# A change to a kernel

A Trainium2 kernel in raw Bass. Each change is traced through the code before it is run; then its result is given, and at the end why.

## The inputs

From the reference program:

~~~python
D_MODEL = 1024
BATCH = 1
SEQ = 256
DEPTH = 2
CHUNK = 64
HEAD_DIM = 64
A_Q_HEADS = 6
A_KV_HEADS = 2
A_GROUP = A_Q_HEADS // A_KV_HEADS
A_WINDOW = 128
A_PREV = A_WINDOW // CHUNK - 1
B_GROUPS = 4
B_BLOCK = 128
C_HEADS = 6
C_PREV = 8
C_REL_CLIP = 256
C_REL_SIZE = CHUNK + C_REL_CLIP
A_WIDTH = A_Q_HEADS * HEAD_DIM
A_KV_WIDTH = A_KV_HEADS * HEAD_DIM
B_WIDTH = B_GROUPS * HEAD_DIM
C_WIDTH = C_HEADS * HEAD_DIM
MIX_WIDTH = A_WIDTH + B_WIDTH + C_WIDTH
_A_END = A_WIDTH + 2 * A_KV_WIDTH
_B_END = _A_END + 2 * B_WIDTH
IN_SPLITS = [A_WIDTH, A_WIDTH + A_KV_WIDTH, _A_END, _A_END + B_WIDTH, _B_END, _B_END + C_WIDTH, _B_END + 2 * C_WIDTH]
IN_WIDTH = _B_END + 3 * C_WIDTH
D_FF = 2816
N_EXPERTS = 8
TOP_K = 2
D_FF_EXPERT = 3584
N_DENSE = (DEPTH + 1) // 2
N_MOE = DEPTH // 2
EPS = 1e-6
NEG_INF = -1e30
kernel_name = 'hybrid_chunk_causal_head_groups_moe'
_drawn_inputs = setup_inputs
def setup_inputs(seed: int = 0) -> dict:
    key = jax.random.key(seed)
    ks = jax.random.split(key, 24)
    def nrm(k, shape, scale):
        return jax.random.normal(k, shape, jnp.float32) * scale
    return {
        'x': nrm(ks[0], (BATCH, SEQ, D_MODEL), 1.0),
        'g_mix': 1.0 + nrm(ks[1], (DEPTH, D_MODEL), 0.02),
        'w_in': nrm(ks[2], (DEPTH, D_MODEL, IN_WIDTH), D_MODEL ** -0.5),
        'qn_a': 1.0 + nrm(ks[3], (DEPTH, HEAD_DIM), 0.02),
        'kn_a': 1.0 + nrm(ks[4], (DEPTH, HEAD_DIM), 0.02),
        'sinks_a': nrm(ks[5], (DEPTH, A_Q_HEADS), 1.0),
        'ln_b_g': 1.0 + nrm(ks[6], (DEPTH, B_WIDTH), 0.02),
        'ln_b_b': nrm(ks[7], (DEPTH, B_WIDTH), 0.02),
        'w_s': nrm(ks[8], (DEPTH, B_GROUPS, B_BLOCK, B_BLOCK), B_BLOCK ** -0.5),
        'b_s': 1.0 + nrm(ks[9], (DEPTH, B_GROUPS, B_BLOCK), 0.1),
        'qn_c': 1.0 + nrm(ks[10], (DEPTH, HEAD_DIM), 0.02),
        'kn_c': 1.0 + nrm(ks[11], (DEPTH, HEAD_DIM), 0.02),
        'rel_bias_c': nrm(ks[12], (DEPTH, C_HEADS, C_REL_SIZE), 0.5),
        'g_out': 1.0 + nrm(ks[13], (DEPTH, MIX_WIDTH), 0.02),
        'w_out': nrm(ks[14], (DEPTH, MIX_WIDTH, D_MODEL), MIX_WIDTH ** -0.5),
        'g_ffn': 1.0 + nrm(ks[15], (DEPTH, D_MODEL), 0.02),
        'w_gate_d': nrm(ks[16], (N_DENSE, D_MODEL, D_FF), D_MODEL ** -0.5),
        'w_up_d': nrm(ks[17], (N_DENSE, D_MODEL, D_FF), D_MODEL ** -0.5),
        'w_down_d': nrm(ks[18], (N_DENSE, D_FF, D_MODEL), D_FF ** -0.5),
        'w_router': nrm(ks[19], (N_MOE, D_MODEL, N_EXPERTS), D_MODEL ** -0.5),
        'w_gate_e': nrm(ks[20], (N_MOE, N_EXPERTS, D_MODEL, D_FF_EXPERT), D_MODEL ** -0.5),
        'w_up_e': nrm(ks[21], (N_MOE, N_EXPERTS, D_MODEL, D_FF_EXPERT), D_MODEL ** -0.5),
        'w_down_e': nrm(ks[22], (N_MOE, N_EXPERTS, D_FF_EXPERT, D_MODEL), D_FF_EXPERT ** -0.5),
    }
def setup_inputs(seed=0):
    import zlib
    import numpy as np
    out = dict(_drawn_inputs(seed))
    spreads = {}
    factors = {'qn_a': 3.198,
     'kn_a': 2.995,
     'ln_b_g': 4.859,
     'ln_b_b': 4.976,
     'qn_c': 3.123,
     'kn_c': 3.328,
     'sinks_a': 50.184}
    for name, (base, spread) in spreads.items():
        noise = np.random.default_rng([zlib.crc32(name.encode()), seed]).standard_normal(out[name].shape)
        drawn = base * np.exp(spread * noise) if base else spread * noise
        out[name] = jnp.asarray(drawn.astype(out[name].dtype))
    for name, factor in factors.items():
        out[name] = (out[name] * factor).astype(out[name].dtype)
    return out
~~~

## The kernel

This version passes the check below. Parts that the changes do not touch are left out, as marked.

~~~python
from contextlib import ExitStack
import concourse.bass as bass
from concourse import mybir
F32 = mybir.dt.float32
F32R = mybir.dt.float32r
I32 = mybir.dt.int32
U32 = mybir.dt.uint32
ALU = mybir.AluOpType
ACT = mybir.ActivationFunctionType
AX_X = mybir.AxisListType.X
P = 128
TILES = 2
D = 1024
KD = D // P
CHUNK = 64
HEAD = 64
AQ, AKV, BG, CH = 6, 2, 4, 6
COL_AQ, COL_AK, COL_AV = 0, 384, 512
COL_BU, COL_BV = 640, 896
COL_CQ, COL_CK, COL_CV = 1152, 1536, 1920
IN_WIDTH = 2304
IN_BANKS = 2
# ... lines 23 to 26 left out
EXPERTS = 8
# ... lines 28 to 33 left out
SLOT = 2048
RAW = 6
SPLIT = 3
NARROW = SLOT // KD
IN_SLOTS = IN_WIDTH // NARROW
OUT_SLOTS = D // NARROW
FF_CHUNKS = DFF // NARROW
FF_SLOTS = 3 * FF_CHUNKS
DENSE_SLOTS = LAYERS * (IN_SLOTS + OUT_SLOTS) + FF_SLOTS
BASE_IN = (0, IN_SLOTS + OUT_SLOTS + FF_SLOTS)
BASE_OUT = (IN_SLOTS, BASE_IN[1] + IN_SLOTS)
# ... lines 45 to 52 left out
ITEMS = EXPERTS + MAX_OVER
SCATTER_BANKS = (7, 6, 4, 5)
MARGIN_AT = 4
LANDING = 16
assert ITEM_SLOTS % RAW == 0 and ITEM_SLOTS % SPLIT == 0
RAW_SHIFT = -BASE_MOE % RAW
SPLIT_SHIFT = -BASE_MOE % SPLIT
def raw_place(j):
    return (j + RAW_SHIFT) % RAW
def split_place(j):
    return (j + SPLIT_SHIFT) % SPLIT
# ... lines 64 to 76 left out
def hybrid_trunk(nc, x, g_mix, w_in, qk_gain, sinks, ln_g, ln_b, w_s, b_s, rel, g_out, w_out, g_ffn,
                 w_gate_d, w_up_d, w_down_d, w_router, w_gate_e, w_up_e, w_down_e, out):
    ctx = ExitStack()
    with ctx:
# ... lines 81 to 84 left out
        ps = ctx.enter_context(nc.psum_tensor("ps", [P, 8, 512], F32))
        raw = sb("raw", [P, RAW, SLOT])
        high = sb("high", [P, SPLIT, SLOT], F32R)
        low = sb("low", [P, SPLIT, SLOT], F32R)
        xr = sb("xr", [P, TILES, D])
        hn = sb("hn", [P, TILES, D])
        gain = sb("gain", [P, D])
        turned_h = sb("turned_h", [P, TILES * D], F32R)
        turned_l = sb("turned_l", [P, TILES * D], F32R)
        th = turned_h[:, :].rearrange("p (k n) -> p k n", k=KD)
        tl = turned_l[:, :].rearrange("p (k n) -> p k n", k=KD)
        work = sb("work", [P, 20 * P])
# ... lines 97 to 102 stand in the diff
        lnb = sb("lnb", [P, BG * HEAD])
        small = sb("small", [P, 320])
        taken = [0]
        def cols(n):
            taken[0] += n
            assert taken[0] <= 320
            return small[:, taken[0] - n:taken[0]]
        bs = cols(BG)
        qkg = cols(4)
        sink = cols(AQ)
        ss_x = cols(2 * LAYERS * TILES)
# ... lines 114 to 118 left out
        var_b = cols(8)
        rs_b = cols(8)
# ... lines 121 to 123 left out
        esink = cols(12).rearrange("p (n t) -> p n t", t=TILES)
# ... lines 125 to 131 left out
        before = sb("before", [P, P])
        ones = sb("ones", [P, P])
        silu = work[:, 0:512]
        acted = work[:, 512:1024]
        part_h = sb("part_h", [P, 512], F32R)
        part_l = sb("part_l", [P, 512], F32R)
        wr = sb("wr", [P, KD * EXPERTS])
        wr_hl = sb("wr_hl", [P, KD, 2 * EXPERTS], F32R)
        logitsT = sb("logitsT", [2 * EXPERTS, TILES * P])
        stack = sb("stack", [2 * EXPERTS, EXPERTS])
        route = work[:, 2304:2560]
# ... lines 143 to 172 left out
        with nc.sbuf_tensor("proj", [P, TILES, IN_WIDTH], F32) as proj, nc.sbuf_tensor("qkT", [P, 10, TILES * P], F32) as qkT:
# ... lines 174 to 183 left out
        sems("high_ready", "slot_split", "slot_used", "tile0_done")
        sems("x0_loaded", "x1_loaded", "gain_loaded", "param_loaded", "router_loaded")
        sems("const_made", "const_chain", "dist_made", "masked", "ident_r_made", "router_high", "router_split", "qkg_scaled")
        sems("x_squared", "x_ms", "x_rs", "hn_ready", "turned", "turned_high", "turned_ready", "x_updated")
        sems("evac_a", "evac_d", "qk_squared", "qk_sum", "qk_rs", "qk_normed", "pool_chain")
        sems("gelu_done", "b_chain", "b_var", "b_rs", "b_normed", "b_psum", "b_out")
        sems("qk_turned", "qkT_a", "qkT_d", "scored", "score_in", "max_chain", "nm_ready", "p_ready", "esink_ready")
# ... lines 191 to 200 left out
        def _(sp):
# ... lines 202 to 205 left out
            def send(j, to, src):
                if j >= RAW:
                    sp.wait_ge(s["slot_split"], j - RAW + 1)
                sp.dma_start(to(raw_place(j)), src).then_inc(landed[raw_place(j)], LANDING)
            for t in range(TILES):
                sp.dma_start(xr[:, t, :], x[t * P:(t + 1) * P, :]).then_inc(s[f"x{t}_loaded"], LANDING)
# ... lines 212 to 226 left out
            def put(m, i, to, src):
# ... lines 228 to 230 left out
                sp.dma_start(to(raw_place(j)), src).then_inc(landed[raw_place(j)], LANDING)
# ... lines 232 to 270 left out
            sp.wait_ge(s["m_added"], (extra + EXPERTS) * 4 + 1)
            for t in range(TILES):
                sp.dma_start(out[t * P:(t + 1) * P, :], xr[:, t, :]).then_inc(s["x_stored"], LANDING)
            sp.wait_ge(s["x_stored"], TILES * LANDING)
        @block.gpsimd
        def _(pool):
            loads = [0]
            def load_gain(n):
                row = (g_mix, g_out, g_ffn)[n % 3][n // 3]
                pool.dma_start(gain[:, :], row.partition_broadcast(P)).then_inc(s["gain_loaded"], LANDING)
            def load_params(l):
                for to, src in ((relb[:, :, :], rel[l]), (wsT[:, :, :], w_s[l]), (bs, b_s[l]), (qkg, qk_gain[l]),
                                (lng[:, :], ln_g[l].partition_broadcast(P)), (lnb[:, :], ln_b[l].partition_broadcast(P)),
                                (sink, sinks[l].partition_broadcast(P))):
                    pool.dma_start(to, src).then_inc(s["param_loaded"], LANDING)
                    loads[0] += LANDING
                pool.wait_ge(s["param_loaded"], loads[0])
                pool.wait_ge(s["x_rs"], TILES * (2 * l + 1))
                nc.gpsimd.memset(relb[0:CHUNK, :, CHUNK:P], NEG_INF).then_inc(s["masked"], 1)
                nc.gpsimd.memset(relb[0:CHUNK, :, SCORES - CHUNK:SCORES], NEG_INF).then_inc(s["masked"], 1)
                nc.gpsimd.memset(wsT[CHUNK:P, :, 0:CHUNK], 0.0).then_inc(s["masked"], 1)
                pool.wait_ge(s["masked"], 3 * (l + 1))
# ... lines 293 to 310 left out
            pool.dma_start(wr[:, :], w_router).then_inc(s["router_loaded"], LANDING)
# ... lines 312 to 315 left out
            def mean_eps(to, sums, scale):
                nc.gpsimd.tensor_scalar(to, sums, scale, EPS, ALU.mult, ALU.add).then_inc(s["pool_chain"], 1)
# ... lines 318 to 327 left out
            for l in range(LAYERS):
# ... lines 329 to 340 left out
                for cut, squared in ((slice(0, 4), 4), (slice(4, 6), 6)):
                    pool.wait_ge(s["group_squared"], 6 * l + squared)
                    nc.gpsimd.tensor_tensor(ss_g[:, cut], ss_g[:, cut], inv_n[:, cut], ALU.mult).then_inc(s["pool_chain"], 1)
# ... lines 344 to 367 left out
            for v in range(MAX_OVER):
                r(nc.gpsimd.tensor_scalar(pick, over_at, float(v), None, ALU.is_equal))
                r(nc.gpsimd.tensor_tensor(pick, pick, over, ALU.mult))
                both = pick.unsqueeze(1).broadcast_to([P, TILES, EXPERTS])
                for table, less in ((item_rank, float(P)), (item_gate, 0.0)):
                    r(nc.gpsimd.tensor_tensor(picked, table[:, :, 0:EXPERTS], both, ALU.mult))
                    col = table[:, :, EXPERTS + v]
                    sum_experts(col, picked)
                    if less:
                        r(nc.gpsimd.tensor_scalar(col, col, -less, None, ALU.add))
                r(nc.gpsimd.tensor_tensor(picked[:, 0, :], pick, count_up[:, 0:EXPERTS], ALU.mult))
# ... lines 379 to 381 left out
        def _(act):
            at = [0]
            def high_to(m):
                for j in range(at[0], m + 1):
                    act.wait_ge(landed[raw_place(j)], LANDING * landings(j))
                    if j >= SPLIT:
                        act.wait_ge(s["slot_used"], j - SPLIT + 1)
                    nc.scalar.activation(high[:, split_place(j), :], raw[:, raw_place(j), :], ACT.Copy)\
                        .then_inc(s["high_ready"], 1)
                at[0] = max(at[0], m + 1)
            def square_rows(n, need):
                for t in range(TILES):
                    need(t)
                    c = TILES * n + t
                    nc.scalar.activation(work[:, t * D:(t + 1) * D], xr[:, t, :], ACT.Square,
# ... lines 397 to 405 left out
            act.sem_inc(s["evac_a"], IN_BANKS)
            square_rows(0, lambda t: act.wait_ge(s[f"x{t}_loaded"], LANDING))
            act.wait_ge(s["const_made"], 13)
            nc.scalar.activation(ident_r[:, :], ident[:, :], ACT.Copy).then_inc(s["ident_r_made"], 1)
            for l in range(LAYERS):
                base, after = BASE_IN[l], BASE_OUT[l]
                high_to(base + SPLIT - 1)
                for t in range(TILES):
                    turn_high(6 * l + t)
                def exps(n):
                    for t, (lo, hi) in enumerate(((0, P), (P, SCORES))):
                        e = nc.scalar.activation(S[:, n % 6, lo:hi], S[:, n % 6, lo:hi], ACT.Exp,
                                                 bias=nm[:, n, t:t + 1], accum_out=total[:, n, t:t + 1])
                    e.then_inc(s["p_ready"], 1)
                def qk_copy(bank, pair, g, turned):
                    act.wait_ge(s["qk_turned"], 10 * l + turned)
                    nc.scalar.activation(qkT[:, pair:pair + 2, :], ps[:, bank, :].rearrange("p (a n) -> p a n", a=2),
                                         ACT.Copy, scale=qkg[:, g:g + 1]).then_inc(s["qkT_a"], 1)
                def pt_copy(n):
                    act.wait_ge(s["p_turned"], 12 * l + n + 1)
                    if n >= 2:
                        act.wait_ge(s["pv_done"], 12 * l + n - 1)
                    nc.scalar.activation(PT[:, n % 2, :], ps[:, 4 + n % 2, 0:SCORES], ACT.Copy).then_inc(s["PT_a"], 1)
                def both_in(c):
                    act.wait_ge(s["evac_a"], IN_BANKS + IN_SLOTS * l + c + 1)
                    act.wait_ge(s["evac_d"], IN_BANKS + IN_SLOTS * l + c + 1)
                def square_group(g):
                    to, col, width = OUT_GROUPS[g]
                    for t in range(TILES):
# ... lines 435 to 452 stand in the diff
                            nc.scalar.activation(hn[:, t, 0:512], proj[:, t, COL_AQ:COL_AV], ACT.Square)\
                                .then_inc(s["qk_squared"], 1)
                    if c == 2 and l == 0:
# ... lines 456 to 461 stand in the diff
                            nc.scalar.activation(proj[:, t, COL_BU:COL_CQ], proj[:, t, COL_BU:COL_CQ], ACT.Gelu)\
                                .then_inc(s["gelu_done"], 1)
                    if c == 7:
                        both_in(c)
# ... lines 466 to 471 stand in the diff
                pt_copy(2)
                pt_copy(4)
                for n in range(AQ, AQ + CH):
                    if n in (AQ, AQ + 3):
                        act.wait_ge(s["nm_ready"], 3 * l + (2 if n == AQ else 3))
                    exps(n)
                    if n >= AQ + 2 and n % 2 == 0:
                        pt_copy(n - 2)
                    if n == AQ + 3:
                        act.wait_ge(s["b_out"], 4 * (l + 1))
# ... lines 482 to 492 left out
                high_to(after + OUT_SLOTS + SPLIT - 1)
# ... lines 494 to 497 left out
                if l == 0:
                    def ff_silu(c):
                        up = ff_slots(c)[1]
                        for t in range(TILES):
                            act.wait_ge(s["tile0_done" if t == 0 else "slot_used"], up + 1)
                            if c > 0:
                                act.wait_ge(s["ff_acted"], 2 * (c - 1) + t + 1)
                            nc.scalar.activation(silu[:, 256 * t:256 * t + 256], ps[:, t, 0:NARROW], ACT.Silu)\
                                .then_inc(s["ff_silu"], 1)
                    def ff_high(c):
                        for t in range(TILES):
                            act.wait_ge(s["ff_turned"], 2 * c + t + 1)
                            if c > 0:
                                act.wait_ge(s["slot_used"], ff_slots(c - 1)[2] + 1)
                            nc.scalar.activation(part_h[:, 256 * t:256 * t + 256], ps[:, 6 + t, 0:256], ACT.Copy)\
                                .then_inc(s["ff_high"], 1)
                    for c in range(FF_CHUNKS):
                        if c > 0:
                            high_to(ff_slots(c)[0] + SPLIT)
                            ff_high(c - 1)
                        high_to(ff_slots(c)[1] + SPLIT)
                        ff_silu(c)
                    high_to(ff_slots(FF_CHUNKS - 1)[1] + 4)
                    ff_high(FF_CHUNKS - 1)
                    square_rows(2, lambda t: act.wait_ge(s["x_updated"], 8 + 2 * (t + 1)))
            for t in range(TILES):
                nc.scalar.activation(rows_h[:, t, :], hn[:, t, :], ACT.Copy).then_inc(s["rows_high"], 1)
            act.wait_ge(s["logitsT_psum"], 1)
            nc.scalar.activation(logitsT[:, :], ps[0:2 * EXPERTS, 7, 0:TILES * P], ACT.Copy).then_inc(s["logitsT_read"], 1)
            act.wait_ge(s["route_chain"], MARGIN_AT)
            nc.scalar.activation(emargin, margin, ACT.Exp).then_inc(s["emargin_ready"], 1)
# ... lines 529 to 535 left out
            act.wait_ge(s["slot_used"], DENSE_SLOTS + 2)
            nc.scalar.activation(silu, ps[:, 0, :], ACT.Silu).then_inc(s["m_silu"], 1)
            high_to(BASE_MOE + SPLIT - 1)
            def item_body(i, last=False):
                used = lambda m: i * ITEM_SLOTS + (BASE_MOE + m + 1)
                def high_item(m):
                    j = BASE_MOE + m
                    act.wait_ge(landed[raw_place(j)], i * (ITEM_SLOTS // RAW * LANDING) + LANDING * landings(j))
                    act.wait_ge(s["slot_used"], used(m - SPLIT))
# ... lines 545 to 547 left out
                for m in range(SPLIT, slots):
                    if not last and m == step_slots(EX_CHUNKS)[2][1] + SPLIT:
                        act.wait_ge(s["slot_used"], used(m - SPLIT))
# ... lines 551 to 554 left out
                    for k in range(1, EX_CHUNKS + 1):
                        if m == 6 * (k - 1) + 1 + SPLIT and not (last and k == EX_CHUNKS):
                            act.wait_ge(s["slot_used"], used(m - SPLIT))
# ... lines 558 to 567 left out
                if last:
                    act.wait_ge(s["m_turned"], (i + 1) * EX_CHUNKS)
                    nc.scalar.activation(part_h[:, :], ps[:, 6, :], ACT.Copy).then_inc(s["m_part_high"], 1)
                    act.wait_ge(s["slot_used"], used(CLOSE_SLOTS - 1))
# ... lines 572 to 583 left out
        def _(dve):
            at = [0]
            chains = {}
            def link(name, ins):
                chains[name] = chains.get(name, 0) + 1
                ins.then_inc(s[name], 1)
                dve.wait_ge(s[name], chains[name])
# ... lines 591 to 597 left out
            def normed_rows(n, u, gains):
                for t in range(TILES):
                    dve.wait_ge(s["x_rs"], TILES * n + t + 1)
                    dve.wait_ge(s["gain_loaded"], LANDING * gains)
                    c = TILES * n + t
                    nc.vector.scalar_tensor_tensor(hn[:, t, :], xr[:, t, :], rs_x[:, c:c + 1], gain[:, :],
                                                   ALU.mult, ALU.mult).then_inc(s["hn_ready"], 1)
            def turn_low(u, parts=None):
                t = u % TILES
                for q, n in parts or ((0, 2 * u), (1, 2 * u + 1)):
# ... lines 608 to 610 left out
                    nc.vector.tensor_tensor(tl[cut], ps[:, bank, :].rearrange("p (k n) -> p k n", k=4),
                                            th[cut].bitcast(F32), ALU.subtract).then_inc(s["turned_ready"], 1)
            dve.sem_inc(s["evac_d"], IN_BANKS)
# ... lines 614 to 621 left out
            nc.vector.tensor_tensor(stack[:, :], ident[0:2 * EXPERTS, 0:EXPERTS], ident[0:2 * EXPERTS, EXPERTS:2 * EXPERTS],
                                    ALU.add).then_inc(s["stack_made"], 1)
            for l in range(LAYERS):
                base, after = BASE_IN[l], BASE_OUT[l]
# ... lines 626 to 629 left out
                def scale_a():
                    dve.wait_ge(s["qk_rs"], 2 * l + 1)
                    for t in range(TILES):
                        r = rs_q[:, 8 * t:8 * t + 8]
                        for half in range(2):
                            cut = slice(3 * half, 3 * half + 3)
                            q = proj[:, t, COL_AQ + 192 * half:COL_AQ + 192 * half + 192].rearrange("p (h d) -> p h d", d=HEAD)
                            nc.vector.tensor_tensor(paired[:, t, 0:3, half, :], q,
                                                    r[:, cut].unsqueeze(2).broadcast_to([P, 3, HEAD]), ALU.mult)
                        k = proj[:, t, COL_AK:COL_AV].rearrange("p (h d) -> p h d", d=HEAD)
                        nc.vector.tensor_tensor(paired[:, t, 3, :, :], k, r[:, AQ:].unsqueeze(2).broadcast_to([P, AKV, HEAD]),
                                                ALU.mult).then_inc(s["qk_normed"], 1)
                def scale_c():
                    dve.wait_ge(s["qk_rs"], 2 * l + 2)
                    for t in range(TILES):
                        v = proj[:, t, COL_CQ:COL_CV].rearrange("p (h d) -> p h d", d=HEAD)
                        r = rs_q[:, 16 + 12 * t:28 + 12 * t].unsqueeze(2).broadcast_to([P, 2 * CH, HEAD])
                        nc.vector.tensor_tensor(v, v, r, ALU.mult).then_inc(s["qk_normed"], 1)
                bv = proj[:, :, COL_BV:COL_CQ].rearrange("p t (g d) -> p t g d", d=HEAD)
                def sum_squares(first, n):
                    nc.vector.tensor_reduce(ss_q[:, first:first + TILES * n].rearrange("p (t h) -> p t h", t=TILES),
                                            hn[:, :, 0:n * HEAD].rearrange("p t (h d) -> p t h d", d=HEAD),
                                            AX_X, ALU.add).then_inc(s["qk_sum"], 1)
                def qk_copy(bank, pair, g, turned):
                    dve.wait_ge(s["qk_turned"], 10 * l + turned)
                    for a in range(2):
                        i = nc.vector.tensor_scalar(qkT[:, pair + a, :], ps[:, bank, 256 * a:256 * a + 256],
                                                    qkg[:, g + a:g + a + 1], None, ALU.mult)
                    i.then_inc(s["qkT_d"], 1)
                def score_a(h):
                    dve.wait_ge(s["scored"], 12 * l + h + 1)
                    slope = 2.0 ** (-8.0 * (h + 1) / AQ)
                    link("max_chain", nc.vector.scalar_tensor_tensor(S[:, h, :], dist[:, :], -slope, ps[:, 4 + h % 4, 0:SCORES],
                                                                     ALU.mult, ALU.add))
                    nc.vector.tensor_reduce(mx[:, h, 0:1], S[:, h, 0:P], AX_X, ALU.max)
                    nc.vector.tensor_reduce(mx[:, h, 1:2], S[:, h, P:SCORES], AX_X, ALU.max).then_inc(s["score_in"], 1)
                def score_c(h):
                    n = AQ + h
                    dve.wait_ge(s["scored"], 12 * l + n + 1)
                    dve.wait_ge(s["p_turned"], 12 * l + h + 1)
                    for t, (lo, hi) in enumerate(((0, P), (P, SCORES))):
                        i = nc.vector.tensor_tensor_reduce(S[:, h, lo:hi], ps[:, h % 4, lo:hi], relb[:, h, lo:hi], 1.0, -3e38,
                                                           ALU.add, ALU.max, mx[:, n, t:t + 1])
                    i.then_inc(s["score_in"], 1)
                def minus_max(first):
                    dve.wait_ge(s["score_in"], 12 * l + first + 3)
                    nc.vector.tensor_scalar(nm[:, first:first + 3, :], mx[:, first:first + 3, :], -1.0, None, ALU.mult)\
                        .then_inc(s["nm_ready"], 1)
# ... lines 678 to 682 left out
                def weigh(n0, col):
                    dve.wait_ge(s["pv_done"], 12 * l + n0 + 6)
                    for t in range(TILES):
                        v = proj[:, t, col:col + 384].rearrange("p (h d) -> p h d", d=HEAD)
                        r = total[:, n0:n0 + 6, t:t + 1].broadcast_to([P, 6, HEAD])
                        nc.vector.tensor_tensor(v, ps[:, 6 + t, 0:384].rearrange("p (h d) -> p h d", d=HEAD), r, ALU.mult)\
                            .then_inc(s["o_ready"], 1)
                def norm_groups(groups, done):
                    dve.wait_ge(s["group_rs"], 2 * l + done)
                    dve.wait_ge(s["gain_loaded"], LANDING * (3 * l + 2))
                    for t in range(TILES):
                        for g in groups:
                            to, col, width = OUT_GROUPS[g]
                            i = nc.vector.scalar_tensor_tensor(hn[:, t, to:to + width], proj[:, t, col:col + width],
                                                               rs_g[:, TILES * g + t:TILES * g + t + 1], gain[:, to:to + width],
# ... lines 698 to 771 stand in the diff
                score_c(1)
# ... lines 773 to 778 stand in the diff
                link("den_chain", nc.vector.reciprocal(total[:, 0:AQ, :], total[:, 0:AQ, :]))
                weigh(0, COL_AQ)
                score_c(4)
                score_c(5)
                minus_max(AQ + 3)
                pt_copy(7)
                pt_copy(9)
                norm_groups((0, 1), 1)
                dve.wait_ge(s["p_ready"], 12 * (l + 1))
                link("den_chain", nc.vector.reciprocal(total[:, AQ:, :], total[:, AQ:, :]))
                pt_copy(11)
# ... lines 790 to 792 left out
                weigh(AQ, COL_CQ)
# ... lines 794 to 796 left out
                for c in range(OUT_SLOTS):
                    low_to(after + c + SPLIT)
                    for t in range(TILES):
                        dve.wait_ge(s["tile0_done" if t == 0 else "slot_used"], after + c + 1)
                        v = xr[:, t, c * NARROW:(c + 1) * NARROW]
                        nc.vector.tensor_tensor(v, v, ps[:, 4 + 2 * (c % 2) + t, 0:NARROW], ALU.add)\
# ... lines 803 to 806 left out
                if l == 0:
                    def ff_mul(c):
                        up = ff_slots(c)[1]
                        for t in range(TILES):
                            dve.wait_ge(s["tile0_done" if t == 0 else "slot_used"], up + 1)
# ... lines 812 to 814 left out
                            nc.vector.tensor_tensor(acted[:, 256 * t:256 * t + 256], silu[:, 256 * t:256 * t + 256],
                                                    ps[:, t, NARROW:2 * NARROW], ALU.mult).then_inc(s["ff_acted"], 1)
                    def ff_low(c):
                        for t in range(TILES):
                            dve.wait_ge(s["ff_high"], 2 * c + t + 1)
                            nc.vector.tensor_tensor(part_l[:, 256 * t:256 * t + 256], ps[:, 6 + t, 0:256],
                                                    part_h[:, 256 * t:256 * t + 256].bitcast(F32), ALU.subtract)\
                                .then_inc(s["ff_ready"], 1)
                    for c in range(FF_CHUNKS):
                        low_to(ff_slots(c)[1] + SPLIT)
                        ff_mul(c)
                        if c + 1 < FF_CHUNKS:
                            low_to(ff_slots(c + 1)[0] + SPLIT)
# ... lines 828 to 830 left out
                    for t in range(TILES):
                        dve.wait_ge(s["tile0_done" if t == 0 else "slot_used"], BASE_FF + FF_SLOTS)
                        for q in range(2):
                            v = xr[:, t, 512 * q:512 * q + 512]
                            nc.vector.tensor_tensor(v, v, ps[:, 2 + 2 * t + q, :], ALU.add).then_inc(s["x_updated"], 1)
            for t in range(TILES):
                dve.wait_ge(s["rows_high"], t + 1)
                nc.vector.tensor_tensor(rows_l[:, t, :], hn[:, t, :], rows_h[:, t, :].bitcast(F32), ALU.subtract)\
                    .then_inc(s["rows_ready"], 1)
            r = lambda ins: link("route_chain", ins)
# ... lines 841 to 853 left out
            nc.vector.tensor_tensor(chosen, first, second, ALU.add).then_inc(s["chosen_ready"], 1)
# ... lines 855 to 885 left out
            dve.wait_ge(s["slot_used"], BASE_MOE)
            dve.wait_ge(s["m_silu"], 1)
            nc.vector.tensor_tensor(acted, silu, ps[:, 1, :], ALU.mult).then_inc(s["m_acted"], 1)
            def item_body(i, last=False):
# ... lines 890 to 896 left out
                def mul_of(k):
                    dve.wait_ge(s["slot_used"], used(step_slots(k)[1][1]))
# ... lines 899 to 912 left out
                def add_result():
                    for n, (q, t) in enumerate(((0, 0), (0, 1), (1, 0), (1, 1))):
                        dve.wait_ge(s["m_scattered"], i * 4 + (n + 1))
                        v = xr[:, t, 512 * q:512 * q + 512]
                        nc.vector.scalar_tensor_tensor(v, ps[:, SCATTER_BANKS[n], :], item_gate[:, t, bass.ds(i, 1)], v,
                                                       ALU.mult, ALU.add).then_inc(s["m_added"], 1)
# ... lines 919 to 946 left out
            with dve.If(extra > 0):
                with dve.Fori(0, extra) as v:
                    item_body(v + (EXPERTS - 1))
            item_body(extra + (EXPERTS - 1), last=True)
        @block.tensor
        def _(pe):
            eight = lambda t_, j: t_[:, split_place(j), :].rearrange("p (k n) -> p k n", k=KD)
# ... lines 954 to 959 left out
            def turn(u, ready, parts=(0, 1)):
                pe.wait_ge(s["hn_ready"], ready)
                for q in parts:
                    for k in range(4):
                        c = (4 * q + k) * P
                        m = nc.tensor.transpose(ps[:, (u % 2) * 2 + q, k * P:(k + 1) * P], hn[:, u % TILES, c:c + P],
                                                ident[:, :])
                    m.then_inc(s["turned"], 1)
            def project(j, places, free=None, counts=None):
                for t in range(TILES):
                    if counts:
                        pe.wait_ge(s[free], counts[t])
                    for k in range(KD):
                        rows = slice(t * P, (t + 1) * P)
                        m = three(places[t], th[:, k, rows], tl[:, k, rows], eight(high, j)[:, k, :], eight(low, j)[:, k, :],
                                  k == 0, k == KD - 1)
                    m.then_inc(s["tile0_done" if t == 0 else "slot_used"], 1)
            pe.wait_ge(s["const_made"], 13)
            for l in range(LAYERS):
                base, after = BASE_IN[l], BASE_OUT[l]
# ... lines 980 to 982 left out
                def turn_pairs(pairs, bank):
                    for n, pair in enumerate(pairs):
                        for t in range(TILES):
                            if pair < 4:
                                src = paired[:, t, pair, :, :].rearrange("p a d -> p (a d)")
                            else:
                                src = proj[:, t, COL_CQ + (pair - 4) * P:COL_CQ + (pair - 3) * P]
# ... lines 990 to 992 left out
                def score(n):
                    if n < AQ:
                        half, q, k = n // 3, n % 3, 3
                    else:
                        half, q, k = (n - AQ) % 2, 4 + (n - AQ) // 2, 7 + (n - AQ) // 2
                    pe.wait_ge(s["qkT_a"], 3 * l + (1 if n < AQ else 3))
                    pe.wait_ge(s["qkT_d"], 2 * l + (1 if n < AQ else 2))
                    h = n if n < AQ else n - AQ
                    if h >= 4:
                        pe.wait_ge(s["score_in"], 12 * l + n - 3)
                    bank = h % 4 + (4 if n < AQ else 0)
                    rows = slice(half * HEAD, (half + 1) * HEAD)
                    nc.tensor.matmul(ps[:, bank, 0:P], qkT[rows, q, 0:P], qkT[rows, k, 0:P], start=True, stop=True)
                    nc.tensor.matmul(ps[:, bank, P:SCORES], qkT[rows, q, P:2 * P], qkT[rows, k, :], start=True, stop=True)\
# ... lines 1007 to 1014 stand in the diff
                        m = nc.tensor.transpose(ps[:, 4 + n % 2, b * P:(b + 1) * P], S[:, n % 6, b * P:(b + 1) * P], ident[:, :])
                    m.then_inc(s["p_turned"], 1)
                def values(n):
                    h = n if n < AQ else n - AQ
                    col = COL_AV + (h // 3) * HEAD if n < AQ else COL_CV + h * HEAD
                    if n == AQ:
                        pe.wait_ge(s["o_ready"], 4 * l + 2)
                    pe.wait_ge(s["PT_a" if n % 2 == 0 else "PT_d"], 6 * l + n // 2 + 1)
                    to = slice(h * HEAD, (h + 1) * HEAD)
                    nc.tensor.matmul(ps[:, 6, to], PT[:, n % 2, 0:P], proj[:, 0, col:col + HEAD], start=True, stop=True)
                    for b in range(2):
                        m = nc.tensor.matmul(ps[:, 7, to], PT[:, n % 2, (b + 1) * P:(b + 2) * P], proj[:, b, col:col + HEAD],
                                             start=b == 0, stop=b == 1)
                    m.then_inc(s["pv_done"], 1)
                for c in range(IN_SLOTS):
                    pe.wait_ge(s["slot_split"], base + c + 1)
                    pe.wait_ge(s["evac_a"], IN_SLOTS * l + c + 1)
                    pe.wait_ge(s["evac_d"], IN_SLOTS * l + c + 1)
                    project(base + c, [ps[:, 2 * (c % IN_BANKS) + t, 0:NARROW] for t in range(TILES)])
# ... lines 1034 to 1051 stand in the diff
                pe.wait_ge(s["evac_a"], IN_BANKS + IN_SLOTS * (l + 1))
                pe.wait_ge(s["evac_d"], IN_BANKS + IN_SLOTS * (l + 1))
                pe.wait_ge(s["qk_normed"], 4 * l + 4)
                turn_pairs(range(4, 10), 0)
                turn_p(2)
# ... lines 1057 to 1069 stand in the diff
                    turn_p(n)
                    if n > AQ:
                        values(n - 1)
                    if n == AQ + CH - 1:
                        for t in range(TILES):
                            turn(6 * l + 2 + t, HN_STEPS * l + 3 + t, (0,))
                values(AQ + CH - 1)
                for t in range(TILES):
                    turn(6 * l + 2 + t, HN_STEPS * l + 5 + t, (1,))
                pe.wait_ge(s["turned_ready"], 4 * (3 * l + 1) + 4)
                for c in range(OUT_SLOTS):
# ... lines 1081 to 1083 left out
                    project(after + c, [ps[:, 4 + 2 * (c % 2) + t, 0:NARROW] for t in range(TILES)])
# ... lines 1085 to 1087 left out
                if l == 0:
                    def ff_gate(j, acted_n):
                        pe.wait_ge(s["slot_split"], j[0])
                        project(j[1], [ps[:, t, 0:NARROW] for t in range(TILES)], "ff_acted", acted_n)
                    def ff_up(j):
                        pe.wait_ge(s["slot_split"], j[0])
                        project(j[1], [ps[:, t, NARROW:2 * NARROW] for t in range(TILES)])
# ... lines 1095 to 1103 left out
                    def ff_down(j, ready_n, start, stop):
                        pe.wait_ge(s["slot_split"], j[0])
                        for t in range(TILES):
# ... lines 1107 to 1114 left out
                            m.then_inc(s["tile0_done" if t == 0 else "slot_used"], 1)
# ... lines 1116 to 1134 left out
            pe.wait_ge(s["router_split"], 1)
# ... lines 1136 to 1168 left out
            def columns(slots, away, bank, halves=(0, 1)):
                for a in halves:
# ... lines 1171 to 1175 left out
                    m.then_inc(s["slot_used"], 1)
# ... lines 1177 to 1182 left out
            def down(slots, away, done, start, stop):
                pe.wait_ge(s["m_part_ready"], done + 1)
                for a in range(2):
# ... lines 1186 to 1193 left out
                    m.then_inc(s["slot_used"], 1)
# ... lines 1195 to 1274 left out
~~~

## The check

Each version is built for the chip and then run in the instruction-level simulator with its race detector on. The run must end, and the outputs must be finite and agree with the reference within bounds. A version can fail by a data race, a semaphore race, a deadlock, NaN or inf, wrong values, a read of memory that it has not written, or a refusal by the build. The simulator fills memory that was never written with NaN and refuses most reads of bytes that still belong to an earlier tile.

## Change 1, to the kernel above

~~~diff
--- before.py
+++ after.py
@@ -97,6 +97,7 @@
         S = work[:, 0:6 * SCORES].rearrange("p (h n) -> p h n", h=6)
         relb = sb("relb", [P, CH, SCORES])
         dist = sb("dist", [P, SCORES])
+        centred = work[:, 2048:2560]
         paired = hn[:, 1, :].rearrange("p (t b a d) -> p t b a d", t=TILES, b=4, a=2)
         wsT = sb("wsT", [P, BG, P])
         lng = sb("lng", [P, BG * HEAD])
@@ -435,18 +436,10 @@
                         nc.scalar.activation(hn[:, t, to:to + width], proj[:, t, col:col + width], ACT.Square,
                                              accum_out=ss_g[:, TILES * g + t:TILES * g + t + 1]).then_inc(s["group_squared"], 1)
                 for c in range(IN_SLOTS):
-                    high_to(base + c + SPLIT)
-                    if c == 4:
-                        act.wait_ge(s["qkg_scaled"], l + 1)
-                        qk_copy(4, 0, 0, 2)
-                    if c == 8:
-                        act.wait_ge(s["nm_ready"], 3 * l + 1)
-                        for n in range(AQ):
-                            exps(n)
-                        nc.scalar.activation(esink, esink, ACT.Exp).then_inc(s["esink_ready"], 1)
                     act.wait_ge(s["tile0_done"], base + c + 1)
                     nc.scalar.activation(proj[:, 0, c * NARROW:(c + 1) * NARROW], ps[:, 2 * (c % IN_BANKS), 0:NARROW], ACT.Copy)\
                         .then_inc(s["evac_a"], 1)
+                    high_to(base + c + SPLIT)
                     if c == 1:
                         both_in(c)
                         for t in range(TILES):
@@ -456,6 +449,9 @@
                         act.wait_ge(s["router_loaded"], LANDING)
                         nc.scalar.activation(wr_hl[:, :, 0:EXPERTS], wr[:, :].rearrange("p (k e) -> p k e", k=KD), ACT.Copy)\
                             .then_inc(s["router_high"], 1)
+                    if c == 3:
+                        act.wait_ge(s["qkg_scaled"], l + 1)
+                        qk_copy(4, 0, 0, 2)
                     if c == 4:
                         both_in(c)
                         for t in range(TILES):
@@ -466,6 +462,13 @@
                         for t in range(TILES):
                             nc.scalar.activation(hn[:, t, 0:768], proj[:, t, COL_CQ:COL_CV], ACT.Square)\
                                 .then_inc(s["qk_squared"], 1)
+                        act.wait_ge(s["nm_ready"], 3 * l + 1)
+                        for n in range(2):
+                            exps(n)
+                    if c == 8:
+                        for n in range(2, AQ):
+                            exps(n)
+                        nc.scalar.activation(esink, esink, ACT.Exp).then_inc(s["esink_ready"], 1)
                 pt_copy(0)
                 qk_copy(0, 4, 2, 6)
                 qk_copy(2, 8, 3, 10)
@@ -698,74 +701,59 @@
                                                                ALU.mult, ALU.mult)
                         i.then_inc(s["hn_ready"], 1)
                 for c in range(IN_SLOTS):
+                    dve.wait_ge(s["slot_used"], base + c + 1)
+                    nc.vector.tensor_copy(proj[:, 1, c * NARROW:(c + 1) * NARROW], ps[:, 2 * (c % IN_BANKS) + 1, 0:NARROW])\
+                        .then_inc(s["evac_d"], 1)
                     low_to(base + c + SPLIT)
                     if c == 1:
                         dve.wait_ge(s["param_loaded"], 7 * LANDING * (l + 1))
                         nc.vector.tensor_scalar(qkg[:, 0:4:2], qkg[:, 0:4:2], HEAD ** -0.5, None, ALU.mult)\
                             .then_inc(s["qkg_scaled"], 1)
-                    if c == 2:
                         dve.wait_ge(s["qk_squared"], 4 * l + 2)
                         sum_squares(0, 8)
+                    if c == 2:
+                        scale_a()
                     if c == 3:
-                        scale_a()
-                    if c == 4:
                         dve.wait_ge(s["qkg_scaled"], l + 1)
                         qk_copy(5, 2, 0, 4)
-                    if c == 5:
-                        score_a(0)
-                        score_a(1)
+                        if l == 0:
+                            dve.wait_ge(s["router_high"], 1)
+                            nc.vector.tensor_tensor(wr_hl[:, :, EXPERTS:], wr[:, :].rearrange("p (k e) -> p k e", k=KD),
+                                                    wr_hl[:, :, 0:EXPERTS].bitcast(F32), ALU.subtract)\
+                                .then_inc(s["router_split"], 1)
+                    if c in (4, 5, 6):
+                        score_a(2 * (c - 4))
+                        score_a(2 * (c - 4) + 1)
                     if c == 6:
-                        score_a(2)
-                        score_a(3)
-                    if c == 7:
-                        score_a(4)
-                        score_a(5)
                         dve.wait_ge(s["score_in"], 12 * l + AQ)
                         sinks2 = sink.unsqueeze(2).broadcast_to([P, AQ, TILES])
                         link("max_chain", nc.vector.tensor_tensor(mx[:, 0:AQ, :], mx[:, 0:AQ, :], sinks2, ALU.max))
                         link("max_chain", nc.vector.tensor_scalar(nm[:, 0:AQ, :], mx[:, 0:AQ, :], -1.0, None, ALU.mult))
                         nc.vector.tensor_tensor(esink, sinks2, nm[:, 0:AQ, :], ALU.add).then_inc(s["nm_ready"], 1)
-                    if c == 8:
-                        dve.wait_ge(s["b_psum"], l + 1)
-                        for g in range(BG):
-                            u = proj[:, :, COL_BU + g * HEAD:COL_BU + (g + 1) * HEAD]
-                            nc.vector.scalar_tensor_tensor(u, ps[:, 4, :].rearrange("p (t c) -> p t c", t=TILES)[:, :, g * HEAD:(g + 1) * HEAD],
-                                                           bs[:, g:g + 1], u, ALU.add, ALU.mult).then_inc(s["b_out"], 1)
-                        dve.wait_ge(s["qk_squared"], 4 * l + 4)
-                        sum_squares(16, 12)
-                    dve.wait_ge(s["slot_used"], base + c + 1)
-                    nc.vector.tensor_copy(proj[:, 1, c * NARROW:(c + 1) * NARROW], ps[:, 2 * (c % IN_BANKS) + 1, 0:NARROW])\
-                        .then_inc(s["evac_d"], 1)
-                    if c == 3 and l == 0:
-                        dve.wait_ge(s["router_high"], 1)
-                        nc.vector.tensor_tensor(wr_hl[:, :, EXPERTS:], wr[:, :].rearrange("p (k e) -> p k e", k=KD),
-                                                wr_hl[:, :, 0:EXPERTS].bitcast(F32), ALU.subtract)\
-                            .then_inc(s["router_split"], 1)
-                    if c == 5:
+                    if c == 7:
                         dve.wait_ge(s["gelu_done"], 2 * (l + 1))
                         m4 = mean_b.rearrange("p (t g) -> p t g", t=TILES)
                         link("b_chain", nc.vector.tensor_reduce(m4, bv, AX_X, ALU.add))
                         link("b_chain", nc.vector.tensor_scalar(mean_b, mean_b, 1.0 / HEAD, None, ALU.mult))
                         link("b_chain", nc.vector.tensor_tensor(bv, bv, m4.unsqueeze(3).broadcast_to([P, TILES, BG, HEAD]),
                                                                 ALU.subtract))
-                        b4 = hn[:, 0, 0:512].rearrange("p (t g d) -> p t g d", t=TILES, d=HEAD)
+                        b4 = centred.rearrange("p (t g d) -> p t g d", t=TILES, d=HEAD)
                         link("b_chain", nc.vector.tensor_tensor(b4, bv, bv, ALU.mult))
-                        nc.vector.tensor_reduce(var_b, hn[:, 0, 0:512].rearrange("p (g d) -> p g d", d=HEAD), AX_X, ALU.add)\
+                        nc.vector.tensor_reduce(var_b, centred.rearrange("p (g d) -> p g d", d=HEAD), AX_X, ALU.add)\
                             .then_inc(s["b_var"], 1)
-                    if c == 6:
-                        dve.wait_ge(s["b_rs"], l + 1)
-                        dve.wait_ge(s["param_loaded"], 7 * LANDING * (l + 1))
-                        r4 = rs_b.rearrange("p (t g) -> p t g", t=TILES)
-                        link("b_chain", nc.vector.tensor_tensor(bv, bv, r4.unsqueeze(3).broadcast_to([P, TILES, BG, HEAD]),
-                                                                ALU.mult))
-                        flat = proj[:, :, COL_BV:COL_CQ]
-                        link("b_chain", nc.vector.tensor_tensor(flat, flat, lng[:, :].unsqueeze(1).broadcast_to([P, TILES, 256]),
-                                                                ALU.mult))
-                        nc.vector.tensor_tensor(flat, flat, lnb[:, :].unsqueeze(1).broadcast_to([P, TILES, 256]), ALU.add)\
-                            .then_inc(s["b_normed"], 1)
+                dve.wait_ge(s["qk_squared"], 4 * l + 4)
+                sum_squares(16, 12)
+                dve.wait_ge(s["b_rs"], l + 1)
+                r4 = rs_b.rearrange("p (t g) -> p t g", t=TILES)
+                link("b_chain", nc.vector.tensor_tensor(bv, bv, r4.unsqueeze(3).broadcast_to([P, TILES, BG, HEAD]), ALU.mult))
                 scale_c()
                 pt_copy(1)
                 qk_copy(1, 6, 2, 8)
+                flat = proj[:, :, COL_BV:COL_CQ]
+                link("b_chain", nc.vector.tensor_tensor(flat, flat, lng[:, :].unsqueeze(1).broadcast_to([P, TILES, 256]),
+                                                        ALU.mult))
+                nc.vector.tensor_tensor(flat, flat, lnb[:, :].unsqueeze(1).broadcast_to([P, TILES, 256]), ALU.add)\
+                    .then_inc(s["b_normed"], 1)
                 pt_copy(3)
                 dve.wait_ge(s["masked"], 3 * (l + 1))
                 score_c(0)
@@ -773,6 +761,11 @@
                 pt_copy(5)
                 score_c(2)
                 minus_max(AQ)
+                dve.wait_ge(s["b_psum"], l + 1)
+                for g in range(BG):
+                    u = proj[:, :, COL_BU + g * HEAD:COL_BU + (g + 1) * HEAD]
+                    nc.vector.scalar_tensor_tensor(u, ps[:, 3, :].rearrange("p (t c) -> p t c", t=TILES)[:, :, g * HEAD:(g + 1) * HEAD],
+                                                   bs[:, g:g + 1], u, ALU.add, ALU.mult).then_inc(s["b_out"], 1)
                 score_c(3)
                 dve.wait_ge(s["esink_ready"], l + 1)
                 link("den_chain", nc.vector.tensor_tensor(total[:, 0:AQ, :], total[:, 0:AQ, :], esink, ALU.add))
@@ -1007,8 +1000,6 @@
                         .then_inc(s["scored"], 1)
                 def turn_p(n):
                     pe.wait_ge(s["p_ready"], 12 * l + n + 1)
-                    if n == 0:
-                        pe.wait_ge(s["b_out"], 4 * (l + 1))
                     if n >= 2:
                         pe.wait_ge(s["PT_a" if n % 2 == 0 else "PT_d"], 6 * l + n // 2)
                     for b in range(3):
@@ -1034,18 +1025,12 @@
                     if c == 3:
                         pe.wait_ge(s["qk_normed"], 4 * l + 2)
                         turn_pairs(range(0, 4), 4)
-                    if c in (4, 5, 6):
-                        score(2 * (c - 4))
-                        score(2 * (c - 4) + 1)
-                    if c == 7:
-                        pe.wait_ge(s["b_normed"], l + 1)
-                        pe.wait_ge(s["masked"], 3 * (l + 1))
-                        pe.wait_ge(s["score_in"], 12 * l + AQ)
-                        for t in range(TILES):
-                            for g in range(BG):
-                                m = nc.tensor.matmul(ps[:, 4, t * 256 + g * HEAD:t * 256 + (g + 1) * HEAD], wsT[:, g, :],
-                                                     proj[:, t, COL_BV + g * HEAD:COL_BV + (g + 1) * HEAD], start=True, stop=True)
-                        m.then_inc(s["b_psum"], 1)
+                    if c == 4:
+                        for n in range(4):
+                            score(n)
+                    if c == 5:
+                        score(4)
+                        score(5)
                 turn_p(0)
                 turn_p(1)
                 values(0)
@@ -1057,13 +1042,22 @@
                 values(1)
                 turn_p(3)
                 values(2)
-                for h in range(4):
+                for h in range(3):
                     score(AQ + h)
+                pe.wait_ge(s["b_normed"], l + 1)
+                pe.wait_ge(s["masked"], 3 * (l + 1))
+                for t in range(TILES):
+                    for g in range(BG):
+                        m = nc.tensor.matmul(ps[:, 3, t * 256 + g * HEAD:t * 256 + (g + 1) * HEAD], wsT[:, g, :],
+                                             proj[:, t, COL_BV + g * HEAD:COL_BV + (g + 1) * HEAD], start=True, stop=True)
+                m.then_inc(s["b_psum"], 1)
                 turn_p(4)
                 values(3)
                 turn_p(5)
                 values(4)
                 values(5)
+                pe.wait_ge(s["b_out"], 4 * (l + 1))
+                score(AQ + 3)
                 score(AQ + 4)
                 score(AQ + 5)
                 for n in range(AQ, AQ + CH):
~~~

### Trace

1. The hunks, in order.
- New name `centred = work[:, 2048:2560]`, a view of an existing buffer.
- ACT loop: `high_to` moves behind the evacuation; `qk_copy(4, 0, 0, 2)` moves from c==4 to c==3; `exps(0..1)` run at c==7, and `exps(2..5)` with the esink Exp at c==8 after that trip's evacuation.
- DVE loop: evacuation comes first in each trip; `sum_squares(0, 8)` goes to c==1, `scale_a` to c==2, `score_a` pairs to c==4,5,6, the max and sink block to c==6, the B variance block to c==7 with `centred` instead of `hn[:, 0, 0:512]`. `sum_squares(16, 12)`, the `b_rs` block and the affine step follow the loop.
- DVE later: the `b_out` block reads `ps[:, 3, :]` after `minus_max(AQ)`.
- PE: `turn_p(0)` loses its `b_out` wait; scores 0..3 run at c==4, 4 and 5 at c==5; the B matmuls go to bank 3 after `score(AQ + 2)`; `score(AQ + 3)` waits for `b_out`.

2. Extent of `centred`. `work` is `[P, 20 * P]`, so 2560 columns, and 2048:2560 is in bounds. SCORES follows from the code: `turn_p` transposes three blocks of P into a bank which `pt_copy` reads as `0:SCORES`, and `score` writes `P:SCORES` from the 256 columns of `qkT[rows, k, :]`, so SCORES is 384. Then `S = work[:, 0:6 * SCORES]` takes columns 0:2304. Row n of S occupies 384n to 384n+384, so S row 5 is 1920:2304. The intersection with `centred` is 2048:2304, which is S row 5 at 128:384. Only 2304:2560, the part named `route`, lies outside S.

3. Is S row 5 live when `centred` is written? `score_a(5)` at c==6 writes `S[:, 5, :]` and computes its maxima. Its consumer is ACT: `exps(5)` reads and writes `S[:, n % 6, lo:hi]`, with (lo, hi) = (0, 128) and (128, 384). That is now at ACT's c==8. `turn_p(5)` reads the row later still. On DVE at c==7, the code writes `b4 = centred...` through `link("b_chain", nc.vector.tensor_tensor(b4, bv, bv, ALU.mult))`. So the write falls between the row's producer and its consumers in DVE order.

4. Does any wait hold the `b4` write until `exps(5)` and `turn_p(5)` are done? In the c==7 block DVE waits on `gelu_done` >= 2(l+1), given by ACT at c==4, and on its own `b_chain`. Before it stands `dve.wait_ge(s["slot_used"], base + c + 1)`, which is base+8, PE's slot 7. `low_to(base + 10)` follows; its printed part shows no waits, but it splits values ACT made in `high_to(base + 10)`, which on ACT's queue stands at c==7 before any `exps`. None of these follows `exps(5)`; even `p_ready` is not awaited.

5. Does a wait perhaps put ACT behind the `b4` write? ACT's c==7 has `both_in(7)`, which needs evac_d of 2+9l+8, DVE's evacuation of slot 7, issued before the B block. `nm_ready` >= 3l+1 is given at DVE's c==6. At c==8 ACT waits for `tile0_done` base+9. PE's `project(base + 8)` waits for evac_d >= 9l+9, which with the initial 2 is the evacuation of slot 6, and for `slot_split` base+9, which slot 8 meets from an earlier trip. `high_to(base + 11)` waits for `slot_used` base+9, again PE. ACT is therefore not ordered after `b4` either. The two engines run freely against each other on columns 2048:2304. The Trainium skill's architecture page says engines are independent and synchronize only through semaphores, and that unsynced access to the same memory is a real hazard.

6. What values result? If the `b4` product lands before `exps(5)`, head 5's second-tile scores are replaced by squares of centred B values, while `nm` still comes from the true maxima; softmax for head 5 in rows 128..255 is wrong. If `exps(5)` goes first, the exponentials are overwritten before `turn_p(5)`. For l = 0 and l = 1 the same happens. All are finite or overflow by size, but the unordered pair exists on every schedule.

7. Could a deadlock stop the run before that? DVE c==2 `scale_a` needs qk_rs from the pool, fed by the c==1 sum, fed by ACT's c==1 squares. PE's c==3 `turn_pairs` needs qk_normed 4l+2 from there. ACT's c==3 `qk_copy` needs qk_turned 2, and DVE's needs 4. PE c==4 scores need both copies; `score(4)` and `score(5)` at c==5 need score_in 12l+1 and 12l+2, from DVE's c==4. ACT's c==7 needs nm_ready from DVE's c==6, which needs scored 6 from PE's c==5. No cycle reaches before c==8.

8. Splitting order: `high_to(base + c + SPLIT)` needs slot_used base+c+1, the slot PE just projected; PE's next slot needs only splits already made. This closes.

9. Does the c==7 Square of `hn[:, t, 0:768]` hit `paired` in `hn[:, 1, :]`? PE read `paired` at c==3, and ACT's c==7 evacuation has waited for tile0_done base+8, issued after it; the tensor page states that matmuls complete in program order. `centred` leaving `hn[:, 0, 0:512]` removes that clash with the Square, but moved it onto S.

10. Bank 3 in the B step: the turns of pairs 4..9 fill 1536 columns from bank 0, so banks 0..2. Slot 7's tile 1 was the last user of bank 3, and `pe.wait_ge(s["evac_d"], IN_BANKS + IN_SLOTS * (l + 1))` covers it. `score(AQ + 3)` into bank 3 stands behind `b_out` 4(l+1), and DVE's bank-3 read precedes `score_c(3)`. DVE reaches `b_out` after scores AQ..AQ+2, which PE issues before the B matmuls. This place is sound.

11. The removed `param_loaded` wait before the affine step is kept by the c==1 wait on the same queue. The write of `b_normed` before `pt_copy(3)` needs only the pool's `b_rs`, which `b_var` feeds.

12. Weighing: the rearranged banks, waits and copies hold up. The new buffer does not: its first 256 columns are the live second-tile scores of head 5, written by DVE while ACT's `exps(5)` is pending, with no semaphore between. The forecast is that the race detector reports this pair in layer 0; wrong head-5 values would be the consequence without a detector.

Verdict before the run: it fails with a data race (chance of passing: 3 in 100).

### Result

The version failed with a data race.

~~~text
RaceCondition: Single-core race (core 0)
READ(work) without proper synchronization with prior op WRITE(work) which is DVE instruction #68, but this READ is only synchronized with DVE instructions through #63.
Prior Instruction I-2916 : DVE TensorTensor wait:S[b_chain]>=3 out=[dt.float32@work_set+2048:[[2560, 128], [1, 512]]] in=[dt.float32@proj_set+896:[[4608, 128], [2304, 2], [1, 256]], dt.float32@proj_set+896:[[4608, 128], [2304, 2], [1, 256]]] op=AluOpType.mult  update:S[b_chain]++1
Current Instruction I-1422 : ACT Activation out=[dt.float32@work_set+2048:[[2560, 128], [1, 256]], dt.float32@small_set+201:[[320, 128], [1, 1]]] in=[dt.float32@work_set+2048:[[2560, 128], [1, 256]], dt.float32@small_set+177:[[320, 128], [1, 1]], 1, 0] func=ActivationFunctionType.Exp  update:S[p_ready]++1
~~~

## Trying a fix

Step 4 of the trace found it: the write is the `b4` product, DVE #68, into `work` columns 2048:2560; the read is ACT's `exps(5)` second half at `work_set+2048`, synchronized only through DVE #63. `centred` needs 512 columns with no other live user.

~~~diff
--- before.py
+++ after.py
@@ -98,5 +98,5 @@
         relb = sb("relb", [P, CH, SCORES])
         dist = sb("dist", [P, SCORES])
-        centred = work[:, 2048:2560]
+        centred = hn[:, :, 768:1024]
         paired = hn[:, 1, :].rearrange("p (t b a d) -> p t b a d", t=TILES, b=4, a=2)
         wsT = sb("wsT", [P, BG, P])
@@ -738,7 +738,7 @@
                         link("b_chain", nc.vector.tensor_tensor(bv, bv, m4.unsqueeze(3).broadcast_to([P, TILES, BG, HEAD]),
                                                                 ALU.subtract))
-                        b4 = centred.rearrange("p (t g d) -> p t g d", t=TILES, d=HEAD)
+                        b4 = centred.rearrange("p t (g d) -> p t g d", d=HEAD)
                         link("b_chain", nc.vector.tensor_tensor(b4, bv, bv, ALU.mult))
-                        nc.vector.tensor_reduce(var_b, centred.rearrange("p (g d) -> p g d", d=HEAD), AX_X, ALU.add)\
+                        nc.vector.tensor_reduce(var_b.rearrange("p (t g) -> p t g", t=TILES), b4, AX_X, ALU.add)\
                             .then_inc(s["b_var"], 1)
                 dve.wait_ge(s["qk_squared"], 4 * l + 4)
~~~

Two tiles of 256 columns hold the 512 squares, in the (t, g) order of `var_b`. ACT's c==7 Square stops at column 768, and `paired` was read by PE before the `qk_turned` wait at DVE's c==3. Later writers of columns 768:1024 follow `o_ready` or, on DVE, its wait for `b_rs`, which `b_var` feeds. S row 5 is left alone. The risk is a second fault in the moved blocks or a left-out user of these columns; the printed order shows none. Chance of passing: 88 in 100.

The patched version passed the check.

The passing run confirms that the race is gone and that no second fault showed; it was not run on a chip. The patch cures the fault: the squares leave S, no wait is added, and no overlap or part of the change is given up. That later writers of columns 768:1024 "follow `o_ready`" is, for ACT's `square_group`, a guess at left-out lines.

## Why change 1 failed

The rule is that a write to a slice of a shared buffer must be ordered by a semaphore against every pending reader or writer of it on another engine. It comes from the Trainium skill's architecture page, and a chip could be harmed too: the page says engines synchronize only through semaphores and calls unsynced access to the same memory a real hazard.

Before the change the squares lay in `hn[:, 0, 0:512]` at c == 5, and ACT's c == 7 Square of those columns stood behind `both_in(7)`. No DVE write to `S` row 5 fell between `score_a(5)` and `exps(5)`.

The trace in hindsight. The forecast was right. Steps 2 to 5 decided it, and what they conclude about the order of the two engines holds.

Step 11 is false in "needs only the pool's `b_rs`". On DVE's queue the affine step also stands behind `scale_c()` with its `qk_rs` wait, `pt_copy(1)`, and `qk_copy(1, 6, 2, 8)` with `qk_turned` at 10l + 8. The conclusion survives.

Steps 7 and 11 rest on left-out Pool lines for `qk_rs` and `b_rs`, and step 4 on `low_to`. Step 4 is false where it speaks of a printed part of `low_to`: its definition is left out whole. The patched version's pass settles, for the simulator, the doubts about deadlock, bank 3 and the moved waits; those lines are unchanged there.

To carry over. When scratch for one step is moved into a slice of a shared buffer, work out the columns of every other view of that buffer and check that a semaphore orders the new write after the last pending reader or writer on another engine, and the next such writer after the last use of the scratch.
